# A change to a kernel

A Trainium2 kernel in raw Bass. Each change is traced through the code before it is run; then its result is given, and at the end why.

## The inputs

From the reference program:

~~~python
D_MODEL = 1024
BATCH = 1
SEQ = 512
DEPTH = 2
N_BRANCHES = 4
BRANCH_WIDTH = D_MODEL // 2
D_FF = 2816
ROPE_THETA = 10000.0
NORM_EPS = 1e-6
M2_HEAD_DIM = 64
M2_HEADS = BRANCH_WIDTH // M2_HEAD_DIM
M2_GROUPS = 2
M2_STATE = 64
M2_CONV = 4
M2_CHUNK = 128
M2_CONV_DIM = BRANCH_WIDTH + 2 * M2_GROUPS * M2_STATE
M2_IN = BRANCH_WIDTH + M2_CONV_DIM + M2_HEADS
S5_GROUP = 16
S5_GROUPS = BRANCH_WIDTH // S5_GROUP
S5_STATE = 64
S5_IN = BRANCH_WIDTH
DSA_HEAD_DIM = 64
DSA_HEADS = BRANCH_WIDTH // DSA_HEAD_DIM
DSA_IDX_HEADS = 4
DSA_IDX_DIM = 64
DSA_TOPK = 256
DSA_QBLOCK = 128
DSA_IN = 3 * BRANCH_WIDTH + DSA_IDX_HEADS * DSA_IDX_DIM + DSA_IDX_DIM + DSA_IDX_HEADS
HG_HEADS = 4
HG_KDIM = 128
HG_VDIM = BRANCH_WIDTH // HG_HEADS
HG_CHUNK = 32
HG_IN = 2 * HG_HEADS * HG_KDIM + 2 * BRANCH_WIDTH
D_IN = M2_IN + S5_IN + DSA_IN + HG_IN
IN_SPLITS = [M2_IN, M2_IN + S5_IN, M2_IN + S5_IN + DSA_IN]
kernel_name = "hybrid_gated_ssd_s5_dsa_hgrn2_macaron"
~~~

The reference program's inputs, by name, type and shape:

~~~text
x: float32 [1, 512, 1024]
positions: int32 [1, 512]
ffn1_norm: float32 [2, 1024]
ffn1_w1: float32 [2, 1024, 2816]
ffn1_w3: float32 [2, 1024, 2816]
ffn1_w2: float32 [2, 2816, 1024]
mix_norm: float32 [2, 1024]
w_in: float32 [2, 1024, 5708]
w_gate: float32 [2, 1024, 4096]
w_branch: float32 [2, 4, 512, 1024]
w_out: float32 [2, 1024, 1024]
m2_conv_w: float32 [2, 4, 768]
m2_conv_b: float32 [2, 768]
m2_dt_bias: float32 [2, 8]
m2_a_log: float32 [2, 8]
m2_d: float32 [2, 8]
m2_norm: float32 [2, 512]
s5_lam_re: float32 [2, 32, 64]
s5_lam_im: float32 [2, 32, 64]
s5_b_re: float32 [2, 32, 64, 16]
s5_b_im: float32 [2, 32, 64, 16]
s5_c_re: float32 [2, 32, 16, 64]
s5_c_im: float32 [2, 32, 16, 64]
s5_d: float32 [2, 512]
s5_log_dt: float32 [2, 32]
s5_w_glu: float32 [2, 512, 1024]
dsa_q_norm: float32 [2, 64]
dsa_k_norm: float32 [2, 64]
hg_gamma: float32 [2, 512]
hg_norm: float32 [2, 512]
ffn2_norm: float32 [2, 1024]
ffn2_w1: float32 [2, 1024, 2816]
ffn2_w3: float32 [2, 1024, 2816]
ffn2_w2: float32 [2, 2816, 1024]
~~~

## The kernel

This version passes the check below. Parts that the changes do not touch are left out, as marked.

~~~python
import math
import numpy as np
import concourse.bass as bass
from concourse import mybir
from contextlib import ExitStack
DEPTH, SEQ, DM, DFF = 2, 512, 1024, 2816
BW = DM // 2
P = 128
KT = DM // P
NB = SEQ // P
BT = BW // P
EPS = 1e-6
TOPK = min(256, SEQ // 4)
HG_CHUNK = 32
NCH = SEQ // HG_CHUNK
S5_TILES = 16
S5_Q, S5_CH = 8, 64
S5_POW = 2 * S5_Q + 1
S5_W_TURNS = ((0, 1), (2, 3, 4, 5), (6, 7))
S5_W_BANK = (4, 5, 6, 7, 4, 5, 6, 7)
PI = math.pi
ROUND = 12582912.0
ROUND13 = 1536.0
NEG = -1.0e30
TAKEN = -3.0e38
FF_TILES = DFF // P
THIRDS = [8, 8, 6]
FFN_LOTS = 2 * FF_TILES + KT * len(THIRDS)
ORDER = (1, 2, 0, 3)
# ... lines 30 to 36 stand in the diff
    def take(fill, n):
        out = []
        while fill and (n > 0 or fill[0][0] == "merge"):
            n -= fill[0][0] != "merge"
            out.append(fill.pop(0))
        return out
    def weave(steps, fill):
        out, total, used = [], sum(step[0] != "merge" for step in fill), 0
        for i, step in enumerate(steps):
            upto = (i + 1) * total // len(steps)
            out += [step] + take(fill, upto - used)
            used = upto
        return out
    def merges(g, a=0, b=KT // 2):
        return [step for pair in range(a, b)
                for step in (("gate", g, 2 * pair), ("gate", g, 2 * pair + 1), ("branch", g, pair), ("merge", g, pair))]
    def topk(b, first, to):
        return [("da_topk", b, phase) for phase in range(first, to)]
# ... lines 55 to 68 stand in the diff
        late = [x for x in step if x[0] == "merge"]
        s += [x for x in step if x[0] != "merge"]
    assert not fill and not late
    s += [("att_end",)]
    s += [("m2_decay",), ("m2_conv",)] + merges(2, 0, 1)
    s += weave([("m2_prep", phase) for phase in range(5)] + [("m2_head", h) for h in range(8)], merges(2, 1, 4))
    s += lots(("hf", 1)) + [("m2_norm",)] + [("lot", "hf", i) for i in (1, 2, 3)] + lots(("hq", 2))
    s += [("m2_end",), ("lot", "hq", 2), ("lot", "hq", 3), ("hg_start",)]
    s += [("hg_gates", 0, 0), ("pair", "hv", 0), ("hg_gates", 0, 1), ("pair", "hv", 2), ("hg_gates", 0, 2),
          ("lot", "hg", 0)]
    fill = [("lot", "hg", i) for i in (1, 2, 3)] + merges(0)
    for h in range(4):
        for phase, n in enumerate(HG_FILL):
            s += [("hg_head", h, phase)] + ([("hg_gates", h + 1, phase)] if h < 3 else []) + take(fill, n)
        s += [("hg_norm", h)]
    s += fill
    last = merges(3)
    s += [("hg_end",)] + last[:-2] + [("out_start", 0)] + last[-2:] + [("out_start", 1)] + [("out", i) for i in range(KT)]
    return s
SCRIPT = script()
def mix_lots():
    lots = []
    for step in SCRIPT:
        if step[0] == "lot":
            lots.append(step[1:])
        elif step[0] == "pair":
            lots += [(step[1], step[2]), (step[1], step[2] + 1)]
        elif step[0] == "quad":
            lots += [(step[1], i) for i in range(4)]
        elif step[0] in ("glu", "out"):
            lots.append(step)
        elif step[0] in ("gate", "branch"):
            lots.append((step[0] + str(step[1]), step[2]))
    return lots
MIX = mix_lots()
MIX_LOTS = len(MIX)
NLOT = 2 * FFN_LOTS + MIX_LOTS
MIX0, FFN2_0 = FFN_LOTS, FFN_LOTS + MIX_LOTS
def outputs_of(kind):
    return 2 if kind == "glu" or kind.startswith("branch") else 1
OUT0 = [0]
for _n in range(NLOT):
# ... lines 111 to 129 left out
CON_SIZES = dict(ident=128, upper=512, blk=128, rot=128, hgmask=128, hgreset=512, tvec=64, cnz=64, eye16=16,
# ... lines 131 to 142 left out
def trunk(nc, x_in, positions, w_lots, par_in, s5_in, con_in, gamma_in, out, s5_taps):
    f32, f32r, i32, u32 = mybir.dt.float32, mybir.dt.float32r, mybir.dt.int32, mybir.dt.uint32
    ALU, ACT, AX = mybir.AluOpType, mybir.ActivationFunctionType, mybir.AxisListType
    MUL, ADD, SUB = ALU.mult, ALU.add, ALU.subtract
    AFT = ACT
    ctx = ExitStack()
    with ctx:
        def at(name, shape, dt, tile, byte=0):
            return nc.alloc_sbuf_tensor_at(name, shape, dt, offset=BASE + tile * TILE + byte)
# ... lines 152 to 174 left out
            return con[:, k + a:k + (CON_SIZES[name] if b is None else b)]
        def PR(name, a=0, b=None):
            k = PAR_AT[name]
            return par[:, k + a:k + (PAR_SIZES[name] if b is None else b)]
        def PC(name, i):
            return PR(name, i, i + 1)
        ident, ones = C("ident"), C("upper", P, 2 * P)
        small = at("small", [P, NB, 12], f32, 0, tail + 96 + 2 * TILE)
        small_t = at("small_t", [P, SEQ], f32, ARENA_AT + 31)
        m2_dt = at("m2_dt", [P, 3, NB, 8], f32, 0, tail + 288 + 2 * TILE)
        m2_ea = at("m2_ea", [P, 8], f32, 0, tail + 672 + 2 * TILE)
        A, M, Y = ARENA_AT, MERGED_AT, YHL_AT
        g_hi = at("g_hi", [P, 8, SEQ], f32r, M)
        g_lo = at("g_lo", [P, 8, SEQ], f32r, Y)
        silu_a = at("silu_a", [P, 2, SEQ], f32, A)
        gated = at("gated", [P, 2, SEQ], f32, A + 2)
        sq = at("sq", [P, 2, SEQ], f32, A + 28)
        sq_sum = at("sq_sum", [P, SEQ], f32, A + 27)
        rms = at("rms", [P, NB], f32, A + 30)
        normed = at("normed", [P, 2, SEQ], f32, A + 31)
        gate_th = at("gate_th", [P, 2, SEQ], f32, A + 10)
        extra = -(-(tail + 704 + 2 * TILE + 32) // 32) * 32
        s5_ca = at("s5_ca", [P, 2, 16, S5_Q + 1, 16], f32, A + 4)
        s5_pre = at("s5_pre", [P, 2, 16, P], f32, A + 13)
        s5_cos = at("s5_cos", [P, S5_TILES, S5_CH], f32, A + 21)
        s5_sin = at("s5_sin", [P, S5_TILES, S5_CH], f32, A + 23)
        s5_mag = at("s5_mag", [P, S5_TILES, S5_CH], f32, A + 25)
        s5_tmp = at("s5_tmp", [P, 4 * (S5_Q + 1) * 16], f32, A + 27)
        s5_k = at("s5_k", [P, 24, 16], f32, A + 29)
        s5_pw = at("s5_pw", [P, 5, 16, S5_POW], f32, A + 29, 1536)
        s5_bc = at("s5_bc", [P, 4, 16, 16], f32, 0, extra)
        s5_bp = at("s5_bp", [P, 2, 16, 32], f32, 0, extra + 2 * TILE)
        s5_bbp = at("s5_bbp", [P, 2, 16, 32], f32, 0, extra + 4 * TILE)
        s5_bb = at("s5_bb", [P, 2, 16, 16], f32, 0, extra + 6 * TILE)
        s5_tap = at("s5_tap", [P, 4, 2 * P], f32, 0, extra)
        s5_s = at("s5_s", [P, 2, S5_TILES, S5_CH + 1], f32, 0, extra)
        s5_v = at("s5_v", [P, 32, 4, 16], f32, A)
        s5_u = at("s5_u", [P, 32, S5_CH], f32, A + 27)
        s5_w = at("s5_w", [P, 2, 16, P], f32, M)
        s5_pr = at("s5_pr", [P, 4, 2 * SEQ], f32, M)
        s5_t = at("s5_t", [P, 32, P], f32, Y)
        s5_y2 = at("s5_y2", [P, S5_Q, 2 * P], f32, A)
        gel = at("gel", [P, 2, SEQ], f32, A + 8)
        gel_hi = at("gel_hi", [P, 4, SEQ], f32r, M)
        gel_lo = at("gel_lo", [P, 4, SEQ], f32r, M + 4)
        glu_th = at("glu_th", [P, 2, SEQ], f32, A + 25)
        glu_y = [at("glu_y%d" % i, [P, SEQ], f32, A + t) for i, t in enumerate((3, 12))]
# ... lines 222 to 229 stand in the diff
        da_qi = at("da_qi", [P, 2, SEQ], f32, A + 25)
        da_ki = at("da_ki", [P, SEQ], f32, 0, extra + 5 * TILE)
        da_t = at("da_t", [P, 4, SEQ], f32, A + 27)
        da_r = at("da_r", [P, 4, SEQ], f32, A + 27)
        da_o = at("da_o", [P, 4, P], f32, 0, extra + 6 * TILE)
        m2_xdt = at("m2_xdt", [P, NB, BW], f32, A)
        m2_e = at("m2_e", [P, 2, 1280], f32, A + 4)
        m2_rs = at("m2_rs", [P, SEQ], f32, A + 9)
        m2_xc = at("m2_xc", [P, 6, SEQ], f32, A + 12)
        m2_z = at("m2_z", [P, 4, SEQ], f32, 0, extra)
        m2_cb = at("m2_cb", [P, 2, 1280], f32, A + 22)
        m2_xr = at("m2_xr", [P, 6, SEQ + 3], f32, A + 27)
        m2_yv = at("m2_yv", [P, 4, SEQ], f32, A + 27)
        m2_t = at("m2_t", [P, 2, SEQ], f32, A + 31)
        hq = at("hq", [P, 4, SEQ], f32, A)
        hf = at("hf", [P, 4, SEQ], f32, A + 4)
        hken = at("hken", [P, NB, P], f32, A + 8)
        hlb = at("hlb", [P, 2, 4], f32, A + 9)
        hdec = at("hdec", [P, 2, NCH], f32, A + 9, 64)
        hv = at("hv", [P, NB, BW], f32, A + 12)
        hg = at("hg", [P, 4, SEQ], f32, A + 16)
        he = at("he", [P, 2, 4, SEQ], f32, A + 20)
        hatt = at("hatt", [P, NB, P], f32, A + 28)
        hS = at("hS", [P, NCH, P], f32, A + 29)
        x_nat = at("x_nat", [P, NB, DM], f32, ARENA_AT)
        pos_i = at("pos_i", [P, SEQ], i32, ARENA_AT + 16)
        ang = at("ang", [P, 4, SEQ], f32, ARENA_AT + 17)
        gam = at("gam", [P, DEPTH, 4], f32, ARENA_AT + 21)
        gtmp = at("gtmp", [P, 6, DEPTH, 4], f32, ARENA_AT + 22)
        o_nat = at("o_nat", [P, NB, DM], f32, ARENA_AT)
        banks = nc.alloc_psum_tensor("bank", [P, 8, SEQ], f32)
        bank = [banks[:, i] for i in range(8)]
        LAYER = """raw_in0 raw_in1 raw_in2 raw_in3 hi_done lo_done out_done free0 free1 free2 free3 sq_done sq_used
            sq_sums rstd_ready rstd_spread rms_ready normed_ready h_hi_done h_done g_hi_done g_done act_seq
            dve_seq par_in s5_in s5_step s5_args s5_powers s5_phase s5_rot s5_aj pool_seq s5_ca_ready s5_mag_ready
            s5_gen s5_tap_psum s5_tap_done s5_tap_d s5_tap_out s5_t_in s5_w_psum s5_w_done s5_u_psum
            s5_u_done s5_bu s5_bu_used s5_state s5_taps_in s5_y s5_y2_act s5_y2_dve s5_back s5_y_used m2_zs gel_hi_done
            gel_done glu_y_done y_hi_done y_done small_psum small_done merge_used  da_sq da_ms
            da_rms da_qn da_rot da_rot_done da_rel da_relu da_score da_logit da_max da_exp da_prob
            da_pt_psum da_pt_ready da_pv da_o_done m2_dtb m2_abs m2_dt_ready m2_acs m2_acs_done m2_ct
            m2_xdt_done m2_conv m2_silu m2_cbp m2_cb_done m2_acb m2_seg m2_decay m2_m m2_yp m2_y m2_sq m2_ms
            m2_rms m2_yn hg_e hg_fg hg_lf hg_cum hg_ec hg_ke hg_ket hg_ken hg_attp hg_att hg_upd hg_updu
# ... lines 272 to 278 left out
        S = sems
# ... lines 280 to 324 left out
        def _(pe):
# ... lines 326 to 367 left out
            def norm_sums(r):
# ... lines 369 to 373 left out
                for b in range(NB):
                    m = pe.matmul(bank[6][:, P * b:P * (b + 1)], rms[:, b:b + 1].broadcast_to([P, P]), ident,
# ... lines 376 to 424 left out
            def lot(kind, i):
# ... lines 426 to 428 left out
            def pair(kind, i):
# ... lines 430 to 432 left out
            def glu(i):
                n = LOT_AT[("glu", i)]
# ... lines 435 to 437 left out
            def turn_small():
                wait_taken(pe, out_at("small", 0))
                pe.wait_ge(S["s5_w_done"], 8)
                for b in range(NB):
                    m = pe.transpose(bank[7][:, 16 * b:16 * b + 12], small_t[0:12, P * b:P * (b + 1)],
                                     C("ident")[0:12, 0:12])
# ... lines 444 to 446 left out
            def branch(g, pair):
                n, ready = LOT_AT[("branch%d" % g, pair)], None
                if pair == 0:
# ... lines 450 to 454 left out
            def s5_w_(phase):
                if phase == 0:
                    pe.wait_ge(S["s5_gen"], 1)
                for j in S5_W_TURNS[phase]:
                    if j >= 4:
                        pe.wait_ge(S["s5_w_done"], j - 3)
                    for i in range(4):
                        m = pe.transpose(bank[S5_W_BANK[j]][:, P * i:P * (i + 1)], s5_pre[:, j // 4, 4 * (j % 4) + i],
                                         ident)
                    m.then_inc(S["s5_w_psum"], 1)
            def s5_turn():
# ... lines 466 to 468 left out
                for g in range(32):
                    for a in range(2):
                        m = pe.matmul(bank[4 + g // 8][64 * a:64 * a + 64, 64 * (g % 8):64 * (g % 8 + 1)],
                                      s5_v[:, g].rearrange("p a b -> p (a b)"), ident[:, a::2], start=True, stop=True)
# ... lines 473 to 503 left out
            def s5_back():
                for f in range(2):
                    pe.wait_ge(S["s5_y2_act"], f + 1)
                    pe.wait_ge(S["s5_y2_dve"], f + 1)
                    for t in range(S5_Q):
                        for a in range(2):
                            r = slice(64 * a, 64 * a + 64)
                            m = pe.transpose(bank[4 + 2 * f + a][:, S5_CH * t:S5_CH * (t + 1)],
                                             s5_y2[r, t, P * f:P * (f + 1)], ident[r, r])
# ... lines 513 to 515 left out
            def merge(g, pair):
                pass
            def glu_mul(i):
                pass
            def glu_end(i):
                pass
            def da_square(g):
                pass
            def da_norm(g, phase):
                if g == 0 and phase == 0:
                    pe.wait_ge(S["da_relu"], 12)
                for j in range(4 if phase == 0 else 0):
                    pe.wait_ge(S["da_sq"], 4 * g + j + 1)
                    pe.matmul(bank[4 + j][:, :], C("blk"), da_t[:, j], start=True, stop=True).then_inc(S["da_ms"], 1)
                for j in range(4 if phase == 1 else 0):
                    pe.wait_ge(S["da_qn"], 4 * g + j + 1)
                    pe.matmul(bank[4 + j][:, :], C("rot"), da_qk[:, 4 * g + j], start=True, stop=True) \
                      .then_inc(S["da_rot"], 1)
            def da_index(b):
                if b == 1:
                    pe.wait_ge(S["s5_y_used"], 4)
                    wait_taken(pe, out_at("ki", 0))
                    wait_taken(pe, out_at("qi", 1))
                else:
                    pe.wait_ge(S["da_relu"], 4 * (b - 1))
                for hh in range(4):
                    r = slice(64 * (hh % 2), 64 * (hh % 2) + 64)
                    m = pe.matmul(bank[4 + hh][:, 0:P * (b + 1)], da_qi[r, hh // 2, P * b:P * (b + 1)],
                                  da_ki[r, 0:P * (b + 1)], start=True, stop=True)
                m.then_inc(S["da_rel"], 1)
            def da_topk(b, phase):
                pass
            def logits(u):
                hp, b, e = UNITS[u]
                r = slice(64 * e, 64 * e + 64)
                if u >= 2:
                    pe.wait_ge(S["da_max"], u - 1)
                pe.matmul(bank[4 + u % 2][:, 0:P * (b + 1)], da_qk[r, hp, P * b:P * (b + 1)],
                          da_qk[r, 4 + hp, 0:P * (b + 1)], start=True, stop=True).then_inc(S["da_logit"], 1)
            def turn(u):
                hp, b, e = UNITS[u]
                pe.wait_ge(S["da_prob"], u + 1)
# ... lines 558 to 564 stand in the diff
                h = 2 * hp + e
                pe.wait_ge(S["da_pt_ready"], u + 1)
                if u % 8 == 0 and b:
                    if b == 1:
                        pe.wait_ge(S["da_o_done"], 1)
                    else:
                        pe.wait_ge(S["y_done"], BT * TURN[2] + b)
                for j in range(b + 1):
                    m = pe.matmul(bank[7][64 * e:64 * e + 64, P * hp:P * (hp + 1)], da_v[:, j, 64 * h:64 * h + 64],
                                  da_pt[:, u % 2, P * j:P * (j + 1)], start=(j == 0), stop=(j == b))
# ... lines 575 to 586 stand in the diff
                values(31)
            def m2_decay():
                pass
            def m2_conv():
                pass
            def m2_prep(phase):
                if phase == 0:
                    pe.wait_ge(S["m2_dt_ready"], 1)
                    for b in range(NB):
                        for j in range(b + 1):
                            m = pe.matmul(bank[4][:, 8 * b:8 * b + 8], C("upper", 0, P) if j == b else ones,
                                          m2_dt[:, 1, j], start=(j == 0), stop=(j == b))
                    m.then_inc(S["m2_acs"], 1)
                    pe.wait_ge(S["m2_silu"], 4)
                if phase in (1, 2):
                    for b in range(2 * phase - 2, 2 * phase):
                        if b >= 2:
                            pe.wait_ge(S["m2_xdt_done"], b - 1)
                        for i in range(4):
                            m = pe.transpose(bank[5 + b % 2][:, P * i:P * (i + 1)], m2_xc[:, i, P * b:P * (b + 1)],
                                             ident)
                        m.then_inc(S["m2_ct"], 1)
                if phase < 3:
                    return
                pe.wait_ge(S["m2_silu"], 6)
                pe.wait_ge(S["m2_acs_done"], 1)
                for c in range(4 * (phase - 3), 4 * (phase - 2)):
                    g, j = c // 4, c % 4
                    r = slice(64 * g, 64 * g + 64)
                    if c >= 2:
                        pe.wait_ge(S["m2_cb_done"], c - 1)
                    pe.matmul(bank[4 + 3 * (c % 2)][:, 0:SEQ - P * j], m2_xc[r, 4, P * j:P * (j + 1)],
                              m2_xc[r, 5, P * j:SEQ], start=True, stop=True).then_inc(S["m2_cbp"], 1)
                if phase == 4:
                    pe.wait_ge(S["m2_xdt_done"], 4)
            def decays(h):
                if h >= 2:
                    pe.wait_ge(S["m2_seg"], h - 1)
                for j in range(NB):
                    m = pe.matmul(bank[4 + h % 2][:, P * j:SEQ], m2_dt[:, 1, j, h:h + 1].broadcast_to([P, P]),
                                  C("upper", 0, SEQ - P * j), start=(j == 0), stop=(j == NB - 1))
                m.then_inc(S["m2_acb"], 1)
# ... lines 629 to 657 left out
            def hg_products(h):
# ... lines 659 to 667 left out
                for j in range(NB):
                    t = slice(P * j, P * (j + 1))
                    m = pe.transpose(bank[5][:, t], scr[:, 3, t], ident)
# ... lines 671 to 698 left out
            STEPS = dict(lot=lot, pair=pair, turn_small=turn_small, out=out, out_start=out_start, glu=glu, glu_mul=glu_mul, glu_end=glu_end,
                         gate=gate, branch=branch, merge=merge, da_square=da_square,
                         quad=quad, s5_w=s5_w_, s5_turn=s5_turn, s5_in=s5_in_, s5_out=s5_out, s5_back=s5_back,
                         s5_end=s5_end, da_norm=da_norm, da_index=da_index, da_topk=da_topk, att_start=att_start,
# ... lines 703 to 709 left out
            for b in range(NB):
                pe.wait_ge(S["c_x%d" % b], 16)
                for i in range(KT):
                    m = pe.transpose(bank[i][:, P * b:P * (b + 1)], x_nat[:, b, P * i:P * (i + 1)], ident)
# ... lines 714 to 723 left out
            for b in range(NB):
                for i in range(KT):
                    m = pe.transpose(bank[2 * b + i // 4][:, P * (i % 4):P * (i % 4 + 1)],
                                     x[:, i, P * b:P * (b + 1)], ident)
# ... lines 728 to 780 left out
        def _(pool):
# ... lines 782 to 819 left out
            def mixing():
                pool.wait_ge(S["lo_done"], MIX0 + 4)
                for step in SCRIPT:
                    if step[0] == "lot":
                        after(*step[1:])
                    elif step[0] == "pair":
# ... lines 826 to 830 left out
                    elif step[0] in ("glu", "out"):
# ... lines 832 to 842 left out
        def _(act):
            seq = Order(act, S["act_seq"])
            def chain(ins):
                seq.need(seq.do(ins))
# ... lines 847 to 854 left out
            def norm(r):
# ... lines 856 to 859 left out
                act.activation(rms[:, 0:NB], bank[7][:, 0:NB], AFT.Sqrt, scale=1.0 / DM, bias=epsc[:, :]) \
# ... lines 861 to 894 left out
            def s5_prepare(phase):
                pw = lambda i: s5_pw[:, i].rearrange("p a b -> p (a b)")
                if phase == 0:
                    act.wait_ge(S["par_in"], 16)
                    act.activation(s5_k[:, 0], PR("log_dt"), AFT.Exp).then_inc(S["s5_step"], 1)
                elif phase == 1:
                    act.wait_ge(S["s5_args"], 1)
                    act.activation(pw(0), pw(0), AFT.Exp).then_inc(S["s5_powers"], 1)
                    act.activation(s5_k[:, 12], s5_k[:, 11], AFT.Exp).then_inc(S["s5_powers"], 1)
                    chain(act.activation(pw(2), pw(1), AFT.Abs))
                    act.activation(pw(3), pw(1), AFT.Sin, scale=2 * PI).then_inc(S["s5_powers"], 1)
                    act.activation(pw(2), pw(2), AFT.Sin, scale=-2 * PI, bias=half_pi[:, :]).then_inc(S["s5_powers"], 1)
                elif phase == 2:
                    act.wait_ge(S["s5_phase"], 1)
                    chain(act.activation(s5_cos[:, :, :], s5_sin[:, :, :], AFT.Abs))
                    act.activation(s5_sin[:, :, :], s5_sin[:, :, :], AFT.Sin, scale=2 * PI).then_inc(S["s5_rot"], 1)
                    act.activation(s5_cos[:, :, :], s5_cos[:, :, :], AFT.Sin, scale=-2 * PI, bias=half_pi[:, :]) \
# ... lines 912 to 923 left out
            def split_y(g, i, src, scale=1.0):
                if TURN[g]:
                    wait_out(act, out_at("branch%d" % ORDER[TURN[g] - 1], KT // 2 - 1, 1))
                act.activation(y_hi[:, i], src, AFT.Copy, scale=scale).then_inc(S["y_hi_done"], 1)
            def pair(kind, i):
# ... lines 929 to 937 left out
            def lot(kind, i):
# ... lines 939 to 963 left out
                elif kind == "hg":
                    evac(hg[:, i], n, AFT.Tanh, scale=0.5)
# ... lines 966 to 978 left out
            def gate(g, i):
# ... lines 980 to 984 left out
                act.activation(gate_th[:, i % 2], bank[t % 4][:, :], AFT.Tanh, scale=0.5).then_inc(free[t % 4], 1)
                split_hi(act, n + 4)
            def branch(g, pair):
                split_hi(act, LOT_AT[("branch%d" % g, pair)] + 4)
            def merge(g, pair):
# ... lines 990 to 1027 left out
                    act.wait_ge(S["s5_y_used"], i + 1)
                    act.activation(gel_hi[:, i], gel[:, i % 2], AFT.Copy).then_inc(S["gel_hi_done"], 1)
            def glu(i):
                n = LOT_AT[("glu", i)]
                t = OUT0[n] + 1
                wait_out(act, t)
                if i >= 2:
                    act.wait_ge(S["glu_y_done"], i - 1)
                act.activation(glu_th[:, i % 2], bank[t % 4][:, :], AFT.Tanh, scale=0.5).then_inc(free[t % 4], 1)
                split_hi(act, n + 4)
            def glu_mul(i):
                pass
            def glu_end(i):
                act.wait_ge(S["glu_y_done"], i + 1)
                split_y(1, i, glu_y[i % 2][:, :], scale=0.5)
            def da_square(g):
                if g:
                    act.wait_ge(S["da_rot_done"], 4)
                else:
                    act.wait_ge(S["da_score"], 3)
                wait_taken(act, out_at("qk"[g], 3))
                for j in range(4):
                    act.activation(da_t[:, j], da_qk[:, 4 * g + j], AFT.Square).then_inc(S["da_sq"], 1)
            def da_norm(g, phase):
                if phase:
                    return
                for j in range(4):
                    act.wait_ge(S["da_ms"], 4 * g + j + 1)
                    n = seq.do(act.activation(da_t[:, j], bank[4 + j][:, :], AFT.Ln, scale=1.0 / 64, bias=epsc[:, :]))
                for j in range(4):
                    seq.need(n - 3 + j)
                    act.activation(da_t[:, j], da_t[:, j], AFT.Exp, scale=-0.5).then_inc(S["da_rms"], 1)
            def da_index(b):
                act.wait_ge(S["da_rel"], b)
                if b > 1:
                    act.wait_ge(S["da_score"], b - 1)
                for hh in range(4):
                    act.activation(da_r[:, hh, 0:P * (b + 1)], bank[4 + hh][:, 0:P * (b + 1)], AFT.Relu) \
                       .then_inc(S["da_relu"], 1)
            def da_topk(b, phase):
                pass
            def exps(u):
# ... lines 1070 to 1078 stand in the diff
                w = P * (b + 1)
                act.wait_ge(S["da_pt_psum"], u + 1)
                if u >= 2:
                    act.wait_ge(S["da_pv"], u - 1)
                act.activation(da_pt[:, u % 2, 0:w], bank[6][:, 0:w], AFT.Copy).then_inc(S["da_pt_ready"], 1)
            def high_att(b, src=bank[7][:, :].rearrange("p (h t) -> p h t", t=P)):
                wait_out(act, out_at("branch%d" % ORDER[TURN[2] - 1], KT // 2 - 1, 1))
# ... lines 1086 to 1095 stand in the diff
                        act.wait_ge(S["da_rot_done"], 8)
                        act.activation(da_o[:, :, :].rearrange("p h t -> p (h t)"), bank[7][:, :], AFT.Copy) \
                           .then_inc(S["da_o_done"], 1)
                    elif u == 16:
                        high_att(0, da_o[:, :, :])
                        high_att(1)
                    else:
                        high_att(u // 8 - 1)
            def att_end():
                act.wait_ge(S["da_pv"], 32)
                high_att(3)
            def m2_decay():
                act.wait_ge(S["m2_dtb"], 2)
                act.activation(m2_ea[:, :], PR("a_log"), AFT.Exp).then_inc(S["m2_abs"], 1)
                chain(act.activation(m2_dt[:, 1], m2_dt[:, 1], AFT.Exp, scale=-1.0))
                act.activation(m2_dt[:, 1], m2_dt[:, 1], AFT.Ln, bias=1.0).then_inc(S["m2_abs"], 1)
            def m2_conv():
                for i in range(4):
                    wait_taken(act, out_at("z", i))
                    act.activation(m2_z[:, i], m2_z[:, i], AFT.Silu).then_inc(S["m2_zs"], 1)
                for i in range(6):
                    act.wait_ge(S["m2_conv"], i + 1)
                    act.activation(m2_xc[:, i], m2_xc[:, i], AFT.Silu).then_inc(S["m2_silu"], 1)
            def m2_prep(phase):
                pass
            def m2_head(h):
                for k in ((0, 1) if h == 0 else (h + 1,) if h < 7 else ()):
                    act.wait_ge(S["m2_seg"], k + 1)
                    act.activation(m2_e[:, k % 2], m2_e[:, k % 2], AFT.Exp).then_inc(S["m2_decay"], 1)
            def m2_norm():
                for i in range(BT):
                    act.wait_ge(S["m2_yn"], i + 1)
                    if i >= 2:
                        act.wait_ge(S["m2_ms"], i - 1)
                    act.activation(m2_t[:, i % 2], m2_yv[:, i], AFT.Square).then_inc(S["m2_sq"], 1)
                act.wait_ge(S["m2_ms"], 4)
                chain(act.activation(m2_rs[:, :], bank[4][:, :], AFT.Ln, scale=1.0 / BW, bias=epsc[:, :]))
                act.activation(m2_rs[:, :], m2_rs[:, :], AFT.Exp, scale=-0.5).then_inc(S["m2_rms"], 1)
            def m2_end():
                for i in range(BT):
                    act.wait_ge(S["m2_yn"], BT + i + 1)
                    split_y(0, i, m2_yv[:, i])
# ... lines 1138 to 1141 left out
            def hg_gates(h, phase):
                X = [he[:, h % 2, i] for i in range(4)]
                if phase == 0:
# ... lines 1145 to 1147 left out
                    chain(act.activation(X[0], hf[:, h], AFT.Exp, scale=-1.0))
                    act.activation(hf[:, h], hf[:, h], AFT.Exp).then_inc(S["hg_e"], 1)
# ... lines 1150 to 1152 left out
                else:
                    act.wait_ge(S["hg_cum"], h + 1)
                    act.activation(X[0], X[1], AFT.Exp).then_inc(S["hg_ec"], 1)
                    act.activation(X[2], X[1], AFT.Exp, scale=-1.0).then_inc(S["hg_ec"], 1)
                    act.activation(hdec[:, h % 2], X[1][:, HG_CHUNK - 1::HG_CHUNK], AFT.Exp).then_inc(S["hg_ec"], 1)
                    act.wait_ge(S["hg_lc"], h + 1)
                    act.activation(X[3], X[3], AFT.Exp).then_inc(S["hg_el"], 1)
# ... lines 1160 to 1169 left out
            def hg_norm(h):
                X1 = he[:, h % 2, 1]
                act.wait_ge(S["hg_ms"], h + 1)
                act.activation(X1, bank[7][:, :], AFT.Ln, scale=1.0 / P, bias=epsc[:, :]).then_inc(S["hg_ln"], 1)
                act.wait_ge(S["hg_ln"], h + 1)
                act.activation(X1, X1, AFT.Exp, scale=-0.5).then_inc(S["hg_rms"], 1)
            def hg_end():
                for h in range(4):
                    act.wait_ge(S["hg_yn"], h + 1)
                    split_y(3, h, hf[:, h], scale=0.5)
            STEPS = dict(lot=lot, pair=pair, turn_small=turn_small, out=out, out_start=out_start, glu=glu, glu_mul=glu_mul, glu_end=glu_end,
                         gate=gate, branch=branch, merge=merge, da_square=da_square,
                         quad=quad, s5_w=s5_w_, s5_turn=s5_turn, s5_in=s5_in_, s5_out=s5_out, s5_back=s5_back,
                         s5_end=s5_end, da_norm=da_norm, da_index=da_index, da_topk=da_topk, att_start=att_start,
# ... lines 1184 to 1191 left out
            act.activation(rope_cos[:, :], ang[:, 1], AFT.Sin, scale=-1.0, bias=half_pi[:, :]).then_inc(S["p_trig"], 1)
            act.wait_ge(S["p_gam1"], 1)
            act.activation(gtmp[:, 1], gtmp[:, 0], AFT.Exp).then_inc(S["p_trig"], 1)
# ... lines 1195 to 1220 left out
        def _(dve):
            seq = Order(dve, S["dve_seq"])
            do, need = seq.do, seq.need
            def chain(ins):
                need(do(ins))
# ... lines 1226 to 1294 left out
            TT, TS, STT = V.tensor_tensor, V.tensor_scalar, V.scalar_tensor_tensor
            def low_y(g, i, src, scale=None):
                V.wait_ge(S["y_hi_done"], BT * TURN[g] + i + 1)
                hi = y_hi[:, i].bitcast(f32)
                ins = TT(y_lo[:, i], src, hi, SUB) if scale is None else STT(y_lo[:, i], src, scale, hi, MUL, SUB)
                ins.then_inc(S["y_done"], 1)
            def lot(kind, i):
                pass
            def pair(kind, i):
# ... lines 1304 to 1319 left out
            def branch(g, pair):
                pass
            def merge(g, pair):
                for e in range(2):
                    i = 2 * pair + e
                    tp, tg = out_at("branch%d" % g, pair, e), out_at("gate%d" % g, i)
# ... lines 1326 to 1335 left out
            def s5_prepare(phase):
# ... lines 1337 to 1339 left out
                if phase == 0:
# ... lines 1341 to 1343 left out
                    chain(TS(K(2), K(2), 1.0 / (2 * PI), None, MUL))
                    chain(TS(K(4), K(2), ROUND, -ROUND, ADD, ADD))
                    chain(TT(K(5), K(2), K(4), SUB))
                    do(TT(pw(0), ends(1), powers, MUL))
                    do(TS(K(11), K(1), float(S5_Q), None, MUL))
                    chain(TT(pw(1), ends(5), powers, MUL))
                    chain(TS(pw(2), pw(1), ROUND, -ROUND, ADD, ADD))
                    TT(pw(1), pw(1), pw(2), SUB).then_inc(S["s5_args"], 1)
                elif phase == 1:
# ... lines 1353 to 1355 left out
                    chain(TS(K(6), K(5), float(S5_Q), None, MUL))
                    chain(TS(K(7), K(6), ROUND, -ROUND, ADD, ADD))
                    chain(TT(K(8), K(6), K(7), SUB))
                    chain(TS(K(9), K(8), ROUND13, -ROUND13, ADD, ADD))
# ... lines 1360 to 1363 left out
                    chain(TS(s5_cos[:, :, :], s5_cos[:, :, :], ROUND, -ROUND, ADD, ADD))
                    chain(TT(s5_sin[:, :, :], s5_sin[:, :, :], s5_cos[:, :, :], SUB))
                    chain(TT(s5_sin[:, :, :], s5_sin[:, :, :], s5_mag[:, :, :], ADD))
                    TS(s5_sin[:, :, :], s5_sin[:, :, :], 0.5, -0.5, ALU.min, ALU.max).then_inc(S["s5_phase"], 1)
# ... lines 1368 to 1371 left out
                    do(TS(pw(4), pw(3), -1.0, None, MUL))
                    do(TS(K(13), are, -1.0, None, ADD))
# ... lines 1374 to 1437 left out
            def glu(i):
                pass
            def glu_mul(i):
                t = OUT0[LOT_AT[("glu", i)]]
# ... lines 1442 to 1445 left out
                STT(glu_y[i % 2][:, :], glu_th[:, i % 2], 1.0, bank[t % 4][:, :], ADD, MUL).then_inc(free[t % 4], 1)
                wait_taken(V, t)
                V.sem_inc(S["glu_y_done"], 1)
            def glu_end(i):
                low_y(1, i, glu_y[i % 2][:, :], 0.5)
            def da_square(g):
                pass
            def da_norm(g, phase):
                gain = ("q_norm", "k_norm")[g]
                for j in range(4 if phase == 0 else 0):
                    V.wait_ge(S["da_rms"], 4 * g + j + 1)
                    STT(da_qk[:, 4 * g + j], da_qk[:, 4 * g + j], PR(gain), da_t[:, j], MUL, MUL) \
                        .then_inc(S["da_qn"], 1)
                for j in range(4 if phase == 1 else 0):
                    V.wait_ge(S["da_rot"], 4 * g + j + 1)
                    V.wait_ge(S["da_qn"], 4 * g + j + 1)
                    do(TT(da_t[:, j], bank[4 + j][:, :], rope_sin[:, :], MUL))
                    chain(TT(da_qk[:, 4 * g + j], da_qk[:, 4 * g + j], rope_cos[:, :], MUL))
                    TT(da_qk[:, 4 * g + j], da_qk[:, 4 * g + j], da_t[:, j], ADD).then_inc(S["da_rot_done"], 1)
            def da_index(b):
                if b == 1:
                    V.wait_ge(S["small_done"], 1)
                    chain(V.tensor_copy(da_mb[:, 0:P], C("cmask")))
                w = P * (b + 1)
                scores = da_mb[:, DA_OFF[b]:DA_OFF[b] + w]
                for hh in range(4):
                    V.wait_ge(S["da_relu"], 4 * (b - 1) + hh + 1)
                    sc, r, wi = scores[:, 0:w], da_r[:, hh, 0:w], small[:, b, hh:hh + 1]
                    if hh == 0:
                        chain(TS(sc, r, wi, None, MUL))
                    elif hh < 3:
                        chain(STT(sc, r, wi, sc, MUL, ADD))
                    else:
                        STT(sc, r, wi, sc, MUL, ADD).then_inc(S["da_score"], 1)
                V.wait_ge(S["da_score"], b)
                chain(TT(scores[:, P * b:w], scores[:, P * b:w], C("cmask"), ADD))
            def da_topk(b, phase):
                scores = da_mb[:, DA_OFF[b]:DA_OFF[b] + P * (b + 1)]
                for r in range(TOPK // 8 // TOPK_PHASES):
                    chain(V.max(da_m8[:, :], scores))
                    chain(V.match_replace(scores, da_m8[:, :], scores, TAKEN))
                if phase == TOPK_PHASES - 1:
                    chain(TS(scores, scores, -2.0e38, NEG, ALU.is_gt, MUL))
            def masked(u):
# ... lines 1490 to 1498 stand in the diff
            def normalise(u):
                hp, b, e = UNITS[u]
# ... lines 1501 to 1507 stand in the diff
                TT(y_lo[:, :, t], src, y_hi[:, :, t].bitcast(f32), SUB) \
# ... lines 1509 to 1518 stand in the diff
                    low_att(u // 8 - 1)
            def att_end():
                low_att(3)
            D = lambda i: m2_dt[:, i]
            heads = lambda a: a.unsqueeze(1).broadcast_to([P, NB, 8])
            def m2_decay():
                TT(D(0), small[:, :, 4:12], heads(PR("dt_bias")), ADD).then_inc(S["m2_dtb"], 1)
                V.wait_ge(S["m2_dtb"], 1)
                STT(D(1), D(0), -1.0, D(0), MUL, ALU.max).then_inc(S["m2_dtb"], 1)
            def m2_conv():
                chain(V.memset(m2_xr[:, :, 0:3], 0.0))
                n = {}
                for k in (3, 2, 1, 0):
                    for i in range(6):
                        xs, wk = m2_xr[:, i, k:k + SEQ], PC("conv_w", 6 * k + i)
                        if k == 3:
                            wait_taken(V, out_at("xbc", i))
                            n[i] = do(TS(m2_xc[:, i], xs, wk, PC("conv_b", i), MUL, ADD))
                        else:
                            need(n[i])
                            ins = STT(m2_xc[:, i], xs, wk, m2_xc[:, i], MUL, ADD)
                            if k:
                                n[i] = do(ins)
                            else:
                                ins.then_inc(S["m2_conv"], 1)
                V.wait_ge(S["m2_abs"], 2)
                chain(STT(D(0), D(0), 0.0, D(1), ALU.max, ADD))
                STT(D(1), D(0), -1.0, heads(m2_ea[:, :]), MUL, MUL).then_inc(S["m2_dt_ready"], 1)
            def m2_prep(phase):
                if phase == 0:
                    V.wait_ge(S["m2_acs"], 1)
                    V.tensor_copy(D(2).rearrange("p b h -> p (b h)"), bank[4][:, 0:32]).then_inc(S["m2_acs_done"], 1)
                    V.wait_ge(S["m2_acs_done"], 1)
                for b in range(2 * phase - 2, 2 * phase) if phase in (1, 2) else ():
                    V.wait_ge(S["m2_ct"], b + 1)
                    TT(m2_xdt[:, b].rearrange("p (h d) -> p h d", d=64),
                       bank[5 + b % 2][:, :].rearrange("p (h d) -> p h d", d=64),
                       D(0)[:, b].unsqueeze(2).broadcast_to([P, 8, 64]), MUL).then_inc(S["m2_xdt_done"], 1)
                for c in range(4 * (phase - 3), 4 * (phase - 2)) if phase > 2 else ():
                    g, j = c // 4, c % 4
                    V.wait_ge(S["m2_cbp"], c + 1)
# ... lines 1560 to 1564 left out
            def segments(h):
# ... lines 1566 to 1568 left out
                for j in range(NB):
                    ins = TS(m2_e[:, h % 2, M2_OFF[j]:M2_OFF[j] + SEQ - P * j], bank[4 + h % 2][:, P * j:SEQ],
# ... lines 1571 to 1599 left out
            def hg_start():
# ... lines 1601 to 1604 left out
                chain(TS(hlb[:, 1], hlb[:, 0], -1.0, 1.0, MUL, ADD))
            chunks = lambda a: a.rearrange("p (c t) -> p c t", t=HG_CHUNK)
            def hg_gates(h, phase):
                X = [he[:, h % 2, i] for i in range(4)]
                if phase == 0:
                    V.wait_ge(S["hg_e"], h + 1)
                    do(TS(X[0], X[0], 1.0, None, ADD))
                    chain(TS(hf[:, h], hf[:, h], 1.0, None, ADD))
# ... lines 1613 to 1615 left out
                    TS(X[0], X[0], hlb[:, 1, h:h + 1], hlb[:, 0, h:h + 1], MUL, ADD).then_inc(S["hg_fg"], 1)
                    need(m)
                    chain(TS(hf[:, h], hf[:, h], hlb[:, 1, h:h + 1], None, MUL))
# ... lines 1619 to 1658 left out
            STEPS = dict(lot=lot, pair=pair, turn_small=turn_small, out=out, out_start=out_start, glu=glu, glu_mul=glu_mul, glu_end=glu_end,
                         gate=gate, branch=branch, merge=merge, da_square=da_square,
                         quad=quad, s5_w=s5_w_, s5_turn=s5_turn, s5_in=s5_in_, s5_out=s5_out, s5_back=s5_back,
                         s5_end=s5_end, da_norm=da_norm, da_index=da_index, da_topk=da_topk, att_start=att_start,
# ... lines 1663 to 1731 left out
def kernel(**inputs):
# ... lines 1733 to 1743 left out
    def ffn_lots(w1, w3, w2):
        w1, w3, got, j0 = lots(w1), lots(w3), [], 0
        for J in THIRDS:
# ... lines 1747 to 1749 left out
            fill = _np.zeros((DEPTH, P, 8 - J, P), w.dtype)
            for i in range(KT):
                got.append(_np.concatenate([w[:, i], fill], 2))
# ... lines 1753 to 1770 left out
    parts["glu"] = _np.concatenate([w[:, 0:4], w[:, 4:8]], 3)
# ... lines 1772 to 1801 left out
    put("ident", _np.eye(P))
# ... lines 1803 to 1827 left out
~~~

## The check

Each version is built for the chip and then run in the instruction-level simulator with its race detector on. The run must end, and the outputs must be finite and agree with the reference within bounds. A version can fail by a data race, a semaphore race, a deadlock, NaN or inf, wrong values, a read of memory that it has not written, or a refusal by the build. The simulator fills memory that was never written with NaN and refuses most reads of bytes that still belong to an earlier tile. The race detector takes semaphore waits and drains, with what follows from them, as order. Queue order serves between TensorE's matmuls and transposes, except in the row-tile case below; on another engine it does not order a compute instruction's write after an earlier compute instruction's read, whatever the distance. It also counts as data races, when nothing orders them, two engines on one PSUM bank and 32-partition quadrant, reads included; two matmuls from different row tiles of one tiling mode into one bank and quadrant; and two Pool instructions in which different Q7 cores both read or both write the same 16 partitions, the cores being counted from each operand's start partition. A wait on an engine's compute instruction covers its earlier compute instructions. Most reads of SBUF or PSUM bytes last written under another tensor's name are refused, padding included.

## Change 1, to the kernel above

~~~diff
--- before.py
+++ after.py
@@ -30,7 +30,7 @@
 TURN = {g: i for i, g in enumerate(ORDER)}
 TOPK_PHASES = 8
 HG_FILL = (1, 2, 1)
-LOTS_BY_UNIT = (0, 1, 0, 1, 0, 1, 0, 1) + (1, 0, 1, 1, 0, 1, 1, 1) + (1, 0, 1, 0, 1, 1, 0, 1) + (1, 0, 1, 0, 1, 1, 0, 1)
+LOTS_BY_UNIT = (0, 1, 0, 1, 0, 1, 0, 1) + (1, 0, 1, 0, 1, 1, 0, 1) + (1, 0, 1, 0, 1, 1, 0, 1) + (1, 0, 1, 0, 1, 1, 0, 1)
 def script():
     def lots(*kinds):
         return [("lot", k, i) for k, n in kinds for i in range(n)]
@@ -55,14 +55,16 @@
     s = [("s5_w", 0), ("quad", "u", 0), ("s5_w", 1)] + lots(("small", 1)) + [("s5_w", 2), ("lot", "q", 0), ("turn_small",)]
     s += [("s5_turn",), ("lot", "q", 1), ("s5_in",)] + [("lot", "q", i) for i in (2, 3)] + [("s5_out", 0)]
     s += lots(("k", 2)) + [("s5_out", 1), ("lot", "ki", 0), ("s5_back",), ("lot", "qi", 0), ("s5_end",), ("lot", "qi", 1)]
-    s += [("da_index", 1), ("lot", "k", 2), ("da_index", 2), ("lot", "k", 3), ("da_index", 3), ("da_square", 0)]
-    s += topk(1, 0, 4) + [("pair", "v", 0), ("da_norm", 0, 0), ("pair", "v", 2)] + topk(1, 4, 8) + [("da_norm", 0, 1)]
+    s += [("lot", "k", 2), ("da_index", 1), ("lot", "k", 3), ("da_index", 2), ("glu", 0), ("da_index", 3), ("da_square", 0)]
+    s += [("glu_mul", 0)] + topk(1, 0, 2) + [("glu", 1), ("glu_end", 0), ("da_norm", 0, 0), ("pair", "v", 0), ("glu_mul", 1)]
+    s += [("glu_end", 1), ("da_norm", 0, 1), ("glu", 2), ("da_square", 1), ("glu", 3), ("glu_mul", 2)] + topk(1, 2, 4)
+    s += [("da_norm", 1, 0), ("glu_end", 2), ("pair", "v", 2), ("glu_mul", 3), ("da_norm", 1, 1), ("glu_end", 3)]
+    s += topk(1, 4, 6)
     fill = merges(1) + lots(("xbc", 6), ("z", 4))
-    s += [("glu", 0), ("da_square", 1), ("glu", 1), ("glu_mul", 0), ("da_norm", 1, 0), ("glu_end", 0), ("glu", 2),
-          ("glu_mul", 1), ("da_norm", 1, 1), ("glu_end", 1), ("glu", 3), ("glu_mul", 2), ("glu_end", 2)]
-    s += take(fill, 1) + [("glu_mul", 3), ("glu_end", 3), ("att_start",)] + take(fill, 1)
-    picks = topk(2, 0, 8) + topk(3, 0, 8)
-    late = []
+    s += take(fill, 2) + [("att_start",)] + take(fill, 1)
+    late = [("merge", 1, 0)]
+    s.remove(late[0])
+    picks = topk(1, 6, 8) + topk(2, 0, 8) + topk(3, 0, 8)
     for u in range(32):
         s += [("att", u)] + late + picks[u:u + 1]
         step = take(fill, LOTS_BY_UNIT[u])
@@ -222,8 +224,7 @@
         da_mb = at("da_mb", [P, 1280], f32, A)
         da_st = at("da_st", [P, 32, 4], f32, A + 2, TILE // 2)
         da_m8 = at("da_m8", [P, 8], f32, A + 2, TILE // 2 + 512)
-        da_lg = at("da_lg", [P, 2, SEQ], f32, A + 4)
-        da_p = at("da_p", [P, 2, SEQ], f32, A + 6)
+        da_p = at("da_p", [P, 4, SEQ], f32, A + 4)
         da_pt = at("da_pt", [P, 2, SEQ], f32, A + 8)
         da_qk = at("da_qk", [P, 8, SEQ], f32, A + 13)
         da_v = at("da_v", [P, NB, BW], f32, A + 21)
@@ -558,7 +559,7 @@
                 if u:
                     pe.wait_ge(S["da_pt_ready"], u)
                 for j in range(b + 1):
-                    m = pe.transpose(bank[6][:, P * j:P * (j + 1)], da_p[:, u % 2, P * j:P * (j + 1)], ident)
+                    m = pe.transpose(bank[6][:, P * j:P * (j + 1)], da_p[:, u % 4, P * j:P * (j + 1)], ident)
                 m.then_inc(S["da_pt_psum"], 1)
             def values(u):
                 hp, b, e = UNITS[u]
@@ -575,12 +576,12 @@
                 m.then_inc(S["da_pv"], 1)
             def att_start():
                 pe.wait_ge(S["da_rot_done"], 8)
-                logits(0)
-                logits(1)
+                for u in range(3):
+                    logits(u)
             def att(u):
                 turn(u)
-                if u + 2 < 32:
-                    logits(u + 2)
+                if u + 3 < 32:
+                    logits(u + 3)
                 if u:
                     values(u - 1)
             def att_end():
@@ -1070,9 +1071,7 @@
                 hp, b, e = UNITS[u]
                 w = P * (b + 1)
                 act.wait_ge(S["da_max"], u + 1)
-                if u >= 2:
-                    act.wait_ge(S["da_pt_psum"], u - 1)
-                act.activation(da_p[:, u % 2, 0:w], da_lg[:, u % 2, 0:w], AFT.Exp, scale=0.125,
+                act.activation(da_p[:, u % 4, 0:w], da_p[:, u % 4, 0:w], AFT.Exp, scale=0.125,
                                bias=da_st[:, u, 1:2], accum_out=da_st[:, u, 2:3]).then_inc(S["da_exp"], 1)
             def copy(u):
                 hp, b, e = UNITS[u]
@@ -1086,10 +1085,11 @@
                 act.activation(y_hi[:, :, P * b:P * (b + 1)], src, AFT.Copy).then_inc(S["y_hi_done"], 1)
             def att_start():
                 exps(0)
+                exps(1)
             def att(u):
-                if u < 31:
-                    exps(u + 1)
                 copy(u)
+                if u + 2 < 32:
+                    exps(u + 2)
                 if u % 8 == 0 and u:
                     act.wait_ge(S["da_pv"], u)
                     if u == 8:
@@ -1490,9 +1490,9 @@
                 hp, b, e = UNITS[u]
                 w = P * (b + 1)
                 V.wait_ge(S["da_logit"], u + 1)
-                if u >= 2:
-                    V.wait_ge(S["da_exp"], u - 1)
-                chain(V.tensor_tensor_reduce(out=da_lg[:, u % 2, 0:w], in0=bank[4 + u % 2][:, 0:w],
+                if u >= 4:
+                    V.wait_ge(S["da_pt_psum"], u - 3)
+                chain(V.tensor_tensor_reduce(out=da_p[:, u % 4, 0:w], in0=bank[4 + u % 2][:, 0:w],
                                              in1=da_mb[:, DA_OFF[b]:DA_OFF[b] + w], scale=1.0, scalar=TAKEN,
                                              op0=ADD, op1=ALU.max, accum_out=da_st[:, u, 0:1]))
                 TS(da_st[:, u, 1:2], da_st[:, u, 0:1], -0.125, None, MUL).then_inc(S["da_max"], 1)
@@ -1501,7 +1501,7 @@
                 w = P * (b + 1)
                 V.wait_ge(S["da_exp"], u + 1)
                 chain(V.reciprocal(da_st[:, u, 3:4], da_st[:, u, 2:3]))
-                TS(da_p[:, u % 2, 0:w], da_p[:, u % 2, 0:w], da_st[:, u, 3:4], None, MUL).then_inc(S["da_prob"], 1)
+                TS(da_p[:, u % 4, 0:w], da_p[:, u % 4, 0:w], da_st[:, u, 3:4], None, MUL).then_inc(S["da_prob"], 1)
             def low_att(b, src=bank[7][:, :].rearrange("p (h t) -> p h t", t=P)):
                 V.wait_ge(S["y_hi_done"], BT * TURN[2] + b + 1)
                 t = slice(P * b, P * (b + 1))
@@ -1509,10 +1509,13 @@
                     .then_inc(S["y_done"], 1)
             def att_start():
                 masked(0)
+                masked(1)
+                normalise(0)
             def att(u):
-                normalise(u)
                 if u < 31:
-                    masked(u + 1)
+                    normalise(u + 1)
+                if u + 2 < 32:
+                    masked(u + 2)
                 if u == 16:
                     low_att(0, da_o[:, :, :])
                 if u % 8 == 0 and u > 8:
~~~

### Trace

1. The diff, hunk by hunk.
   - `LOTS_BY_UNIT`: units 8–15 go from 6 lots to 4.
   - Script: `k` 2 and 3 move earlier. `glu` 0 goes between `da_index` 2 and 3. The other glu steps, norms and `v` pairs are interleaved, `topk(1, 6, 8)` moves into the attention units, and `merge 1 0` is delayed.
   - Allocation: `da_lg` (A+4) and `da_p` (A+6) become one `da_p` of four slots at A+4.
   - PE: `turn` reads slot `u % 4`, and logits run three units ahead on banks 4 and 5.
   - ACT: `exps` works in place, without its `da_pt_psum` wait, and runs two units ahead after `copy`.
   - DVE: `masked` writes `da_p[u % 4]` and waits on `da_pt_psum` instead of `da_exp`. `normalise` uses `u % 4` and the order shifts by one unit.

2. Space and legality. `da_v` is `[P, 4, 512]` f32 at A+21, and `da_qi` follows at A+25, so one tile is 2048 bytes. The new `da_p` covers A+4 to A+7, exactly the old two buffers. `da_pt` stays at A+8, and `glu_y` is at A+3 and A+12. The in-place activation has SBUF input and output in f32, and the reduce reads one PSUM and one SBUF tensor. Nothing here is newly illegal.

3. Could a four-slot `da_p` be overwritten early?
   - `masked(4)` waits for `da_pt_psum` ≥ 1, the transposes of unit 0 from slot 0.
   - For u = 16 the value is 13, which is `turn(12)`. For u = 31 it is 28, which is `turn(27)`.
   - `turn` waited for `da_prob`, which follows `normalise`, which waited for `da_exp`. The last ACT read of the slot is therefore covered as well.
   - `exps(u)` waits for `da_max` ≥ u+1, issued after the chained reduce on DVE. This closes the removed waits.

4. Do the logits overrun banks 4 and 5?
   - `logits(2)` writes bank 4 after `da_max` ≥ 1, so `masked(0)` has read it. `logits(3)` waits for 2.
   - `logits(31)`, issued in `att(28)`, waits for 30, which `masked(29)` of DVE `att(27)` gives.
   The banks are handed over in order.

5. Can the new look-ahead deadlock?
   - Start: PE issues logits 0 and 1. DVE `masked(0)` lets logits 2 go. `masked(1)` follows, ACT does `exps` 0 and 1, and DVE does `normalise(0)`.
   - Middle, u = 8: PE `turn(8)` needs `da_prob` 9, from `normalise(8)` in DVE `att(7)`. ACT `copy(8)` needs `turn(8)`. `exps(10)` needs `masked(10)`, which needs `logits(10)` of PE `att(7)` and `da_pt_psum` 7. ACT then waits for `da_pv` 8, from `values(7)` in PE `att(8)`. `values(8)` comes in `att(9)`, after `da_o_done`.
   - Last: `turn(31)` needs `normalise(31)` of DVE `att(30)`, which needs `exps(31)` of ACT `att(29)`.
   No cycle appears.

6. Is the mask ready when first used? `topk(1, 6, 8)` runs in DVE `att(0)` and `att(1)`. There are 18 picks, so those of block 2 end at unit 9 and those of block 3 at unit 17. The `u % 8` and `u // 8` tests put block 1 at units 8–15. `masked(8)` is in `att(6)`, `masked(16)` in `att(14)` and `masked(24)` in `att(22)`, each after its picks. The `merge 1 0` step that is removed was taken with the branch before it, so `s.remove` finds it.

7. Does the moved `glu` 0 meet live data? The two declarations are
   `da_qi = at("da_qi", [P, 2, SEQ], f32, A + 25)` and `glu_th = at("glu_th", [P, 2, SEQ], f32, A + 25)`.
   They are the same 4096 bytes per partition. PE `da_index(3)` reads `da_qi[r, hh // 2, 384:512]`, and for hh = 0 and 1 that is the half at A+25. ACT `glu(0)` writes `glu_th[:, 0]`, all 512 columns of A+25.

8. What orders the write after the read?
   - The old script had `da_index` 3 before `glu` 0. ACT `da_index(3)` waited for `da_rel` ≥ 3, attached to the last of those matmuls, before its later tanh.
   - In the new script ACT runs `da_index(2)` (`da_rel` ≥ 2), then `glu(0)`. Its only waits are `wait_out(act, t)` and, for i ≥ 2, `glu_y_done`; at i = 0 the second is absent.
   - PE issues the glu lot before `da_index(3)`, so the output wait covers earlier matmuls only, not these. The helper body is left out, but it is called for that output `t`.
   - `da_rel` ≥ 3 is waited for only in ACT `da_index(3)`, which now follows the tanh.

9. Could the opposite order hold instead? PE `da_index(3)` waits for `da_relu` ≥ 8, raised by ACT `da_index(2)` before the tanh. That wait does not cover the tanh either. After it, ACT tanh and the PE matmuls are free together, with neither ordered. If the tanh lands first, PE reads tanh values in columns 384:512 under the name `da_qi`, which would be a stale-name read or wrong scores. The unordered pair exists on every schedule.

10. Remaining moves. `glu(1)` writes A+26 after ACT `da_index(3)`, so its write is covered. `da_square(1)` waits for `da_rot_done` ≥ 4, so `da_t` and banks 4–7 are released before group 1. The waits around the moved `k` lots are left out and decide nothing here.

11. Weighing: the attention pipeline closes in every slot traced. The script move leaves ACT's write of `glu_th[:, 0]` unordered with PE's read of `da_qi[:, 0]` in `da_index(3)`. A race detector should report it whatever the timing. A refused read of bytes under another name is possible only if the tanh wins outright. The forecast is a data race.

Verdict before the run: it fails with a data race (chance of passing: 5 in 100).

### Result

The version read memory that it had not written, or went out of bounds.

~~~text
RuntimeError: Attempt to read data for sbuf tensor da_qi_112 (id: 69) accessed memory that's potentially conflicting with
  - glu_th_102 (line 153, 
~~~

## Trying a fix

Steps 7 to 9 found it: the message's `da_qi_112` is `da_qi`, still read by PE `da_index(3)`, and `glu_th_102` is the buffer that ACT `glu(0)` writes at A+25. The message is cut after "line 153,". The repair must put that tanh behind `da_rel` ≥ 3.

~~~diff
--- before.py
+++ after.py
@@ -56,5 +56,5 @@
     s += [("s5_turn",), ("lot", "q", 1), ("s5_in",)] + [("lot", "q", i) for i in (2, 3)] + [("s5_out", 0)]
     s += lots(("k", 2)) + [("s5_out", 1), ("lot", "ki", 0), ("s5_back",), ("lot", "qi", 0), ("s5_end",), ("lot", "qi", 1)]
-    s += [("lot", "k", 2), ("da_index", 1), ("lot", "k", 3), ("da_index", 2), ("glu", 0), ("da_index", 3), ("da_square", 0)]
+    s += [("lot", "k", 2), ("da_index", 1), ("lot", "k", 3), ("da_index", 2), ("da_index", 3), ("glu", 0), ("da_square", 0)]
     s += [("glu_mul", 0)] + topk(1, 0, 2) + [("glu", 1), ("glu_end", 0), ("da_norm", 0, 0), ("pair", "v", 0), ("glu_mul", 1)]
     s += [("glu_end", 1), ("da_norm", 0, 1), ("glu", 2), ("da_square", 1), ("glu", 3), ("glu_mul", 2)] + topk(1, 2, 4)
~~~

ACT now waits for `da_rel` ≥ 3 in `da_index(3)` before the tanh of `glu(0)`, so every read of `da_qi` precedes the write. The lot order of `MIX` is unchanged, since no lot lies between the swapped steps, and the four output banks rotate as before. No space changes. The remaining risk is a second fault in the moved steps or the attention look-ahead, which the early stop hid; their printed waits close, so passing is likely. Chance of passing: 84 in 100.

The patched version passed the check.

The run confirms that the swap removes the refused read and that no further fault shows in the check; it was not run on a chip. ACT's `da_rel` ≥ 3 wait now precedes the tanh, which cures the fault. It gives up `glu` 0 between `da_index` 2 and 3. "The repair must put that tanh behind `da_rel` ≥ 3" is too strong: moving `glu_th` to bytes free at that time would also serve.

## Why change 1 failed

The rule comes from the check and the message: most reads of SBUF or PSUM bytes last written under another tensor's name are refused. Before the change `glu` 0 followed `da_index` 3 in the script, so ACT's `da_rel` wait came before its tanh and protected PE's reads.

A chip could be harmed (not run): the Trainium skill's architecture page calls unsynchronised concurrent access to the same memory a real hazard, and tanh values in `da_qi` would corrupt the index scores.

The trace in hindsight. Steps 7 to 9 reached the real pair, and step 9 even named the stale-name read. Step 11 weighed the two reports wrongly: "A race detector should report it whatever the timing." The run stopped at the refused read instead, so the forecast and the verdict of a data race named the wrong kind of failure. Step 11 assumed, without checking, that the race report would come first. Its next sentence, that a refused read needs the tanh to land first, holds.

The printed queues made the other order a real contender. Once the last Relu of `da_index(2)` is done and the lot's output is ready, ACT's next item is the tanh, while PE's `da_index(3)` needs that same Relu. A read that meets the new name is refused on the spot. The printed code does not fix which lands first, so the kind of failure was less certain than the fault.

Step 1 also miscounts: units 8–15 now hold 1+0+1+0+1+1+0+1 = 5 lots, not 4. That fits: 22 non-merge fill steps less 3 taken before the units leave 19 = 4+5+5+5.

To carry over. When a script step moves across another, compare the addresses of every buffer the two steps touch and find the wait that orders the write after the old reads. If two differently named tensors share the bytes and nothing orders them, weigh a refused stale-name read alongside a race report.
